# A change to a kernel

A Trainium2 kernel in raw Bass. Each change is traced through the code before it is run; then its result is given, and at the end why.

## The inputs

From the reference program:

~~~python
D_MODEL = 1024
BATCH = 1
SEQ = 256
DEPTH = 2
FOURIER_WIDTH = D_MODEL // 2
FOURIER_GROUPS = 4
CONV_WIDTH = D_MODEL // 2
CONV_KERNEL = 31
HEAD_DIM = 64
N_Q_HEADS = D_MODEL // HEAD_DIM
N_KV_HEADS = N_Q_HEADS // 4
WINDOW = 128
BLOCK = 128
ROPE_THETA = 10000.0
N_EXPERTS = 16
EXPERT_FF = D_MODEL
CAPACITY_FACTOR = 2
EPS = 1e-6
N_EVEN = (DEPTH + 1) // 2
N_ODD = DEPTH // 2
F32 = jnp.float32
D_FF = 2816
Q_BLOCK = 128
N_BRANCH = 3
SB_HEADS = 8
SB_HD = 64
MLA_HEADS = 8
MLA_NOPE = 64
MLA_ROPE = 32
MLA_V = 64
MLA_Q_LORA = 256
MLA_KV_LORA = 128
NSA_HEADS = 8
NSA_GROUPS = 2
NSA_REP = NSA_HEADS // NSA_GROUPS
NSA_HD = 64
CMP_LEN = 32
CMP_STRIDE = 16
CMP_HIDDEN = 128
SLC_LEN = 64
SLC_TOPK = 16
SLC_Q_CHUNK = 64
WIN = 512
FORCE_SCORE = 1e3
NEG_INF = -1e30
SB_W = SB_HEADS * SB_HD
NSA_KV_W = NSA_GROUPS * NSA_HD
N_IN = sum(IN_SIZES)
_drawn_inputs = setup_inputs
def setup_inputs(seed=0):
    out = dict(first_inputs(seed))
    for name, value in second_inputs(seed + 1).items():
        if name != "x":
            out[name + "_2"] = value
    return out
def setup_inputs(seed=0):
    import zlib
    import numpy as np
    out = dict(_drawn_inputs(seed))
    spreads = {}
    factors = {'mix_norm_g': 7.908,
     'ffn_norm_g': 4.654,
     'conv_b': 5.565,
     'conv_ln_g': 8.0,
     'conv_ln_b': 8.0,
     'attn_sink': 8.0,
     'router_b': 8.0,
     'mla_q_norm_2': 8.0,
     'mla_kv_norm_2': 5.108,
     'mla_qk_gain_q_2': 8.0,
     'mla_qk_gain_k_2': 8.0,
     'nsa_q_gain_2': 8.0,
     'nsa_k_gain_2': 8.0}
    for name, (base, spread) in spreads.items():
        noise = np.random.default_rng([zlib.crc32(name.encode()), seed]).standard_normal(out[name].shape)
        drawn = base * np.exp(spread * noise) if base else spread * noise
        out[name] = __import__('jax').numpy.asarray(drawn.astype(out[name].dtype))
    for name, factor in factors.items():
        out[name] = (out[name] * factor).astype(out[name].dtype)
    return out
~~~

## The kernel

This version passes the check below. Parts that the changes do not touch are left out, as marked.

~~~python
import itertools
import math
import numpy as np
import concourse.bass as bass
from concourse import mybir
from concourse.alu_op_type import AluOpType as ALU
F32 = mybir.dt.float32
I32 = mybir.dt.int32
F32R = mybir.dt.float32r
ACT = mybir.ActivationFunctionType
AX = mybir.AxisListType
P = 128
S = 256
TT = S // P
D = 1024
KT = D // P
# ... lines 17 to 27 left out
HD = 64
CMP_N = (S - 32) // 16 + 1
C_SBQ, C_SBK, C_SBV, C_CQ, C_CKV, C_KR = 0, 512, 1024, 1536, 1792, 1920
C_NQ, C_CK, C_CV, C_SK, C_SV, C_WK, C_WV, C_GATE, C_MERGE = 1952, 2464, 2592, 2720, 2848, 2976, 3104, 3232, 3256
SLOT = 2048
# ... lines 33 to 40 left out
class Event:
    def __init__(self, nc, name, keys):
        self.name, self.sem, self.n = name, nc.alloc_semaphore("s_" + name), 0
        self.place = {key if type(key) is tuple else (key,): i + 1 for i, key in enumerate(keys)}
    def at(self, *key):
        key = key[0] if len(key) == 1 and type(key[0]) is tuple else key
        return self.sem, self.place[key]
    def inc(self, *key):
        key = key[0] if len(key) == 1 and type(key[0]) is tuple else key
        self.n += 1
        assert self.place[key] == self.n, (self.name, key, self.place[key], self.n)
        return self.sem, 1
class Line:
    def __init__(self, nc, name):
        self.sem, self.n, self.now = nc.alloc_semaphore("s_own_" + name), 0, None
    def own(self):
        self.n += 1
        self.now = (self.sem, self.n)
        return self.sem, 1
    def ev(self, event, *key):
        step = event.inc(*key)
        self.now = event.at(*key)
        return step
def keys(*dims):
    return list(itertools.product(*[range(d) if type(d) is int else d for d in dims]))
def run(steps):
    for _ in steps:
        pass
# ... lines 69 to 85 left out
def constants():
# ... lines 87 to 121 left out
        ok[:, g, g, :] = valid
# ... lines 123 to 128 stand in the diff
        ("mla_q_norm_2", 4), ("mla_kv_norm_2", 2), ("cmp_pos_k_2", 64), ("cmp_pos_v_2", 64)]
# ... lines 130 to 132 left out
    out, at = {}, 0
# ... lines 134 to 160 left out
    return np.ascontiguousarray(np.concatenate([np.asarray(x[n]).reshape(1, k) for n, k in ROWS], 1))
# ... lines 162 to 180 left out
    return np.ascontiguousarray(np.concatenate([t[name] for name, _ in SPECTRUM], 1), dtype=np.float32)
def build(nc, A, consts, n_col, n_row):
    T, V, C, G, Y = nc.tensor, nc.vector, nc.scalar, nc.gpsimd, nc.sync
# ... lines 184 to 191 left out
    hT = sb("hT", KT, S)
    gates_at = -(-nc.sbuf_base // 32) * 32
# ... lines 194 to 198 left out
    stat = sb("stat", 64)
    off, at = {}, 0
# ... lines 201 to 212 left out
    psum = nc.alloc_psum_tensor("psum", [P, 8, 512], F32)
    arena_r = nc.alloc_sbuf_tensor_at("arena_r", [P, ARENA], F32R, offset=arena_at)
# ... lines 215 to 220 stand in the diff
        return const_sb[:, a:a + n]
# ... lines 222 to 232 left out
    class Room:
        def __init__(self, plain, rounded, size, at=0):
            self.plain, self.rounded, self.size, self.top = plain, rounded, size, at
        def take(self, *shape, rounded=False):
            a, n = self.top, int(np.prod(shape))
            self.top += n
            assert self.top <= self.size, self.top
            return shaped((self.rounded if rounded else self.plain)[:, a:a + n], shape)
    def arena_from(at):
        return Room(arena, arena_r, ARENA, at)
# ... lines 243 to 284 left out
    at_.qT, at_.kT, at_.oT = r.take(8, S), r.take(4, S), r.take(8, S)
# ... lines 286 to 313 left out
    ff.hT = r.take(KT, 2 * S, rounded=True)
# ... lines 315 to 319 left out
    mx = Space()
    a = arena_from(0)
    cut_bufs[("mi", 0)] = cut_bufs[("mi", 1)] = [(a.take(SLOT, rounded=True), a.take(SLOT, rounded=True)) for _ in range(2)]
    mx.hT_high, mx.hT_low = a.take(KT, S, rounded=True), a.take(KT, S, rounded=True)
    a, r = arena_from(0), lent_from(0)
    mx.oT = a.take(3, 4, S)
    mark_o = a.top
    mx.nq, mx.kv = a.take(TT, 512), a.take(TT, 512)
    mx.mla_sums, mx.nsa_sums = a.take(TT, 8), a.take(TT, 8)
    mx.vm = a.take(TT, 8, HD)
    mark_mla = a.top
    mx.mqT, mx.mkT = a.take(8, S), a.take(8, S)
    mark_prep = a.top
    mx.merge, mx.low = r.take(3, TT, D), r.take(TT, 416)
    mx.ckT, mx.cvT = r.take(S), r.take(S)
    mx.gates = r.take(TT, 24)
    mark_sb = r.top
    mx.sqT, mx.skT, mx.sv = r.take(4, S), r.take(4, S), r.take(TT, 512)
    mx.z, mx.sp = r.take(2, 3 * P), r.take(2, 3 * P)
    mx.cT, mx.qm, mx.km = a.take(3, S), a.take(TT, 768), a.take(TT, 8, 96)
    mx.mt1, mx.mt2 = a.take(TT, 8, 16), a.take(TT, 8, 16)
    mx.kv5 = mx.kv.rearrange("p t (a b c) -> p t a b c", a=2, b=2)
# ... lines 342 to 353 stand in the diff
    mx.E, mx.pT = a.take(8, 32), a.take(8, P)
    a, r = arena_from(mark_o), lent_from(3 * TT * D)
    mx.y, mx.prod = a.take(TT, D), a.take(2, 512)
    a = arena_from(mark_mla)
    cut_bufs[("mo", 0)] = cut_bufs[("mo", 1)] = [(a.take(SLOT, rounded=True), a.take(SLOT, rounded=True)) for _ in range(2)]
    mx.oT_high, mx.oT_low = r.take(3, 4, S, rounded=True), r.take(3, 4, S, rounded=True)
    r = lent_from(3 * TT * D)
    mx.yT_high, mx.yT_low = r.take(KT, S, rounded=True), r.take(KT, S, rounded=True)
    class E:
        pass
    E.inputs, E.cols_in = nc.alloc_semaphore("s_inputs"), nc.alloc_semaphore("s_cols_in")
    E.ident_in, E.x_in = nc.alloc_semaphore("s_ident_in"), nc.alloc_semaphore("s_x_in")
    E.cond_a = Event(nc, "cond_silu", keys(1))
    E.cond_v = Event(nc, "cond", ["zero", 0])
    E.mod_half = Event(nc, "mod_products", keys(4, 6, 2))
    E.mod_part = Event(nc, "mod_parts", keys(4, 6))
    E.mod_cols = Event(nc, "mod_columns", [(m, c) for m in range(4) for c in range(2 if m == 2 else 1)])
    E.mod_biased = Event(nc, "mod_biased", [(m, c) for m in range(4) for c in range(2 if m == 2 else 1)])
    E.mod_gate = Event(nc, "mod_gate", [(m, n) for m in (0, 1, 3) for n in range(2)])
    E.gate_out = Event(nc, "gate_rows", [(m, n) for m in (0, 1, 2, 3) for n in range(2)])
    E.spread_v, E.spread_p = Event(nc, "spread_wide", keys(1)), Event(nc, "spread_products", keys(1))
    split_shift, split_gain, routed = (0, 2), (5, 6, 7, 8, 9, 10), (1, 3)
    E.x_new = Event(nc, "x_new", keys(11, (0, "half", 1)))
    E.norm_act = Event(nc, "norm_act", keys(11, ("sqrt0", "x0", "sqrt1", "x1")))
    E.norm_r0 = Event(nc, "norm_r0", keys(11))
    E.norm_dve = Event(nc, "norm_dve", keys(11, ("tail", "r1", "x1")))
    E.hT_pe = Event(nc, "hT_turned", [(u, k) for u in range(11) if u != 4 for k in range(KT)])
    E.hT_act = Event(nc, "hT_act", [(u, k) for u in range(4) for k in range(KT) if k % 2])
    E.hT_high = Event(nc, "hT_high", [(u, k) for u in range(11) if u in split_shift + split_gain for k in range(KT)])
    E.hT_dve = Event(nc, "hT_dve", [(u, k) for u in range(11) if u != 4 for k in range(KT) if u not in routed or k % 2 == 0])
    E.gained = Event(nc, "gained", keys(4))
    E.hT_whole = Event(nc, "hT_whole", [(u, k) for u in (6, 9) for k in (0, 4, 5, 6, 1, 2, 3, 7)])
    E.hT_sum = Event(nc, "hT_sum", [(u, k) for u in split_shift for k in range(0, KT, 2)])
# ... lines 387 to 389 left out
    E.cut_high, E.cut_low = Event(nc, "cut_high", pieces), Event(nc, "cut_low", pieces)
    final = {(st, c, n - 1) for st, c, n in stages if st != "mi"} | {("mo", c, p) for c in range(2) for p in (1, 3, 5)}
    products = {"fc": 6, "at": 6, "ff": FT, "mi": 9, "mo": 0}
    E.cut_used = Event(nc, "cut_multiplied", [(st, c, p) for st, c, n in stages for p in range(products[st], n)
                                              if (st, c, p) not in final])
    E.rows = Event(nc, "rows_product", [(st, c, p, b) for st, c, n in stages for p in range(n) if (st, c, p) in final
                                        for b in range(4)])
    E.fc_pe = Event(nc, "fc_pe", ["gate0", "gate1", "value0", "value1", "taps", ("f", 0), ("f", 1), "ahead", ("f", 2), ("f", 3), *[("back", j) for j in range(4)],
                                    "mean"] + [("ch", g) for g in range(4)] + ["var"] + [("seq", g) for g in range(4)])
    E.fc_act = Event(nc, "fc_act", [("sig", n) for n in range(TT)] + ["w", "wx"] + [("uf", n) for n in range(4)] +
                     [("conv", n) for n in range(4)] + [("mid", g) for g in range(4)] + [("std", 0)] + [("yf", g) for g in range(4)] +
                     [(s, n) for n in range(4) for s in ("silu", "yc")])
    E.fc_dve = Event(nc, "fc_dve", [("glu", n) for n in range(TT)] + ["gw"] +
# ... lines 403 to 409 stand in the diff
    E.at_turn = Event(nc, "at_turned", keys(12))
    E.at_even, E.at_odd = Event(nc, "at_even", keys(6)), Event(nc, "at_odd", keys(6))
    E.at_o_high, E.at_o_low = Event(nc, "at_o_high", keys(4)), Event(nc, "at_o_low", keys(4))
    E.rt_pe = Event(nc, "router_pe", keys(2, ["logits", "turn", "aff", "slots"] + [("first", n) for n in range(4)] + ["ret"] +
                                          [("gather", k) for k in range(KT)]))
    E.rt_dve = Event(nc, "router_dve", keys(2, [("xn_low", 0), ("xn_low", 1), "logits", "max", "aff", "slots", "slot_tok", "sel0",
                                                "sel"] + [("first", n) for n in (0, 2)] + ["gated", "ret"] +
                                            [("xg", k) for k in (0, 2, 4, 6)]))
    E.rt_act = Event(nc, "router_act", keys(2, [("xn_high", 0), ("xn_high", 1), "exp"] + [("first", n) for n in (1, 3)] +
                                            [("xg", k) for k in (1, 3, 5, 7)]))
# ... lines 420 to 438 left out
    E.probs = Event(nc, "probs", keys(n_unit))
# ... lines 440 to 446 stand in the diff
    E.filled = Event(nc, "filled", keys(2, 8, TT))
# ... lines 448 to 453 left out
    E.ml_pe = Event(nc, "mla_pe", keys(2, [("c", k) for k in range(3)] + [("q", n) for n in range(4)] +
                                       [("kv", n) for n in range(4)] + [("qT", h) for h in range(8)] + [("kT", h) for h in range(8)]))
    E.ml_act = Event(nc, "mla_act", keys(2, ["sqrt"] + [("v", n) for n in range(4)] + ["q_sqrt"] +
                                         [("qT", h) for h in range(1, 8, 2)] + ["k_sqrt"] + [("kT", h) for h in range(1, 8, 2)]))
# ... lines 458 to 466 stand in the diff
    E.cs_pe = Event(nc, "cmp_scores", keys(2, TT, ("s", "turn", "o")))
# ... lines 468 to 476 left out
    got = {}
# ... lines 478 to 499 left out
    def quad_piece(w, kp):
        rows = w[kp // 2 * 512:(kp // 2 + 1) * 512, :].rearrange("(p k) n -> p (k n)", p=P)
        return lambda s: s[:, 0:2 * D], rows[:, kp % 2 * 2 * D:(kp % 2 + 1) * 2 * D]
    def cols_chunk(w, c0, n, nk=KT, at=0):
        return (lambda s: s[:, at:at + nk * n].rearrange("p (k n) -> p k n", k=nk),
                w[:, c0:c0 + n].rearrange("(k p) n -> p k n", p=P))
    def half_chunk(w, h, c0, n):
        return (lambda s: s[:, 0:4 * n].rearrange("p (k n) -> p k n", k=4),
                w[h * 512:(h + 1) * 512, c0:c0 + n].rearrange("(k p) n -> p k n", p=P))
    at_chunks = [2, 0, 1]
# ... lines 510 to 516 stand in the diff
            n = turn[0]
            turn[0] = (n + 1) % turn[1]
            if owner[n] is not None:
                Y.wait_ge(*owner[n])
            for view, src in pieces:
                Y.dma_start(view(ring_sb[:, n, :]), src).then_inc(slot_sem[n], 16)
                landed[n] += 16
            owner[n] = freed
            got[name] = (ring_sb[:, n, :], slot_sem[n], landed[n])
# ... lines 526 to 530 left out
        def piece(st, c, p, *pieces):
            load((st, c, p), E.cut_low.at(st, c, p, 1), *pieces)
# ... lines 533 to 550 left out
        def swiglu(call, wi, wo):
            for f in range(FT):
                piece("ff", call, f, cols_chunk(wi, f * P, P), cols_chunk(wi, D_FF + f * P, P, at=KT * P))
            for k0 in range(0, FT, 2):
                piece("ff", call, FT + k0 // 2, rows_piece(wo, k0, 2))
        def fill_loads(layer, i):
# ... lines 557 to 587 stand in the diff
                    piece("mo", layer, 2 * i + h, rows_piece(A[name][layer], 2 * h, 2))
            for i in range(4):
                piece("mo", layer, 6 + i, rows_piece(A["w_out_2"][layer], 2 * i, 2))
        Y.dma_start(col_sb[:, :], A["cols"]).then_inc(E.cols_in, 16)
        Y.dma_start(const_sb[:, 0:2 * P], A["consts"][:, 0:2 * P]).then_inc(E.ident_in, 16)
        modulation(0, 0, 4)
        Y.dma_start(x[:, :, :], A["x"].rearrange("a (t p) d -> p (a t) d", p=P)).then_inc(E.x_in, 16)
# ... lines 595 to 639 left out
    def tensor_program():
        def mm(out, lhsT, rhs, start, stop, **kw):
            return T.matmul(out, lhsT, rhs, start=start, stop=stop, **kw)
        def tp(out, in_):
            k = in_.shape[0]
            return T.transpose(out, in_, ident[0:k, 0:k])
# ... lines 646 to 651 left out
        def stay_busy(n, bank):
            for _ in range(n):
                mm(psum[:, bank, :], busy_r[:, 0:P], busy_r[:, :], True, True)
# ... lines 655 to 1123 left out
        def mla_prepare(l):
# ... lines 1125 to 1154 left out
            for v, dst, ready in ((mx.qm, "qT", "q"), (mx.km.rearrange("p t h d -> p t (h d)"), "kT", "k")):
# ... lines 1156 to 1163 left out
                for h in range(8):
# ... lines 1165 to 1167 left out
                    i.then_inc(*E.ml_pe.inc(l, (dst, h)))
                    left[turn] = E.ml_act.at(l, (dst, h)) if h % 2 else E.ml_dve.at(l, (dst, h))
                    turn += 1
# ... lines 1171 to 1199 stand in the diff
                    yield
# ... lines 1201 to 1203 left out
            T.wait_ge(*E.ns_dve.at(l, "roped"))
            for k in range(KT):
                if k >= 3:
                    T.wait_ge(*(E.ns_act.at(l, ("T", k - 3)) if (k - 3) % 2 else E.ns_dve.at(l, ("T", k - 3))))
                for t in range(TT):
# ... lines 1209 to 1218 stand in the diff
                for h in range(8):
# ... lines 1220 to 1239 left out
        def mixer(l):
            u = norm_of_mix[l]
            high, low = mx.hT_high, mx.hT_low
            to_hT(u)
            for n in range(10):
# ... lines 1245 to 1249 left out
                if n >= 4:
                    T.wait_ge(*(E.mi_act.at(l, ("f", n - 4)) if n % 2 else E.mi_dve.at(l, ("f", n - 4))))
                elif n:
                    T.wait_ge(*E.hT_whole.at(u, 3 + n))
                for k in range(KT):
                    if n == 0:
                        T.wait_ge(*E.hT_dve.at(u, k))
                        if k == 4:
                            T.wait_ge(*E.cut_low.at("mi", l, 0, 1))
# ... lines 1259 to 1265 stand in the diff
                    for k in range(4):
                        for t in range(TT):
                            tok = slice(t * P, (t + 1) * P)
# ... lines 1269 to 1282 stand in the diff
            def fillers():
                for n in range(8):
                    slots = [got["fill", l, n, s] for s in range(2)]
                    for t in range(TT):
                        if n + t:
                            T.wait_ge(*(E.filled.at(l, n, 0) if t else E.filled.at(l, n - 1, 1)))
                        for s, (slot, *landed) in enumerate(slots):
                            if t == 0:
                                T.wait_ge(*landed)
# ... lines 1292 to 1297 left out
                                    yield
# ... lines 1299 to 1305 stand in the diff
                yield from compressed(l)
# ... lines 1307 to 1311 left out
            T.wait_ge(*E.ml_act.at(l, ("kT", 7)))
            T.wait_ge(*E.ml_dve.at(l, ("kT", 6)))
# ... lines 1314 to 1373 left out
    def scalar_program():
        def af(out, a, f, **kw):
            return C.activation(out, a, f, **kw)
        def cut(st, c, p, half=None, freed=None):
            slot, *landed = got[st, c, p]
            part = slice(0, SLOT) if half is None else slice(half * SLOT // 2, (half + 1) * SLOT // 2)
# ... lines 1380 to 1574 left out
        def attention(units, base, score_banks=((0, 1), (2, 3)), turn_banks=(4, 5), out_bank=6, bufs=None, late=None, after=None):
# ... lines 1576 to 1584 left out
            def back(u, n):
# ... lines 1586 to 1588 left out
                for kt in range(u["keys"]):
                    C.wait_ge(*E.turned.at(base + n, kt))
                    src = psum[:, turn_banks[kt % len(turn_banks)], :].rearrange("p (j c) -> p j c", j=4)
# ... lines 1592 to 1606 left out
        def windowed():
            high, low = mix_parts
# ... lines 1609 to 1616 left out
            def turned(i, b):
                k = at_turns[i]
                C.wait_ge(*E.at_turn.at(i))
                dst = at_.qT[:, k, :] if k < 8 else at_.kT[:, k - 8, :]
# ... lines 1621 to 1663 left out
        def stick_breaking(l):
            for n in range(4):
# ... lines 1666 to 1674 left out
                if n < 3:
                    C.preload_act_table(ACT.Softplus)
                yield
# ... lines 1678 to 1683 stand in the diff
                turn = 4 + n
                C.wait_ge(*E.ml_dve.at(l, ("k", n)))
                src = psum[:, 4 + turn % 3, :].rearrange("p (h d) -> p h d", d=P)
                af(mx.vm[:, n // 2, 4 * (n % 2):4 * (n % 2) + 4, :], src[:, :, HD:P], ACT.Copy).then_inc(*act.ev(E.ml_act, l, ("v", n)))
            yield
            turn = 8
            for name, dst, key in (("q", mx.mqT, "qT"), ("k", mx.mkT, "kT")):
                yield
                C.wait_ge(*E.ml_dve.at(l, name + "_var"))
                af(mx.mla_sums, mx.mla_sums, ACT.Sqrt).then_inc(*act.ev(E.ml_act, l, name + "_sqrt"))
# ... lines 1694 to 1696 left out
                for h in range(8):
                    if h % 2:
                        C.wait_ge(*E.ml_pe.at(l, (key, h)))
                        af(dst[0:96, h, :], psum[0:96, 4 + turn % 3, 0:S], ACT.Copy).then_inc(*act.ev(E.ml_act, l, (key, h)))
                    turn += 1
# ... lines 1702 to 1716 stand in the diff
                C.wait_ge(*E.ns_dve.at(l, ("var", n)))
                sums = mx.nsa_sums[:, :, 0:heads]
                af(sums, sums, ACT.Sqrt).then_inc(*act.ev(E.ns_act, l, ("sqrt", n)))
# ... lines 1720 to 1724 left out
            for k in range(1, KT, 2):
                C.wait_ge(*E.ns_pe.at(l, k))
                dst = mx.qT[:, k, :] if k < 4 else mx.kT[:, k - 4, :]
# ... lines 1728 to 1736 left out
        def mixer(l):
# ... lines 1738 to 1741 left out
            for n in range(10):
# ... lines 1743 to 1745 left out
                    continue
# ... lines 1747 to 1761 stand in the diff
                    for t in range(TT):
# ... lines 1763 to 1766 left out
                        dst = (mx.nq, mx.kv)[n][:, t, :] if n < 2 else mx.merge[:, (n - 2) // 2, t, n % 2 * 512:(n % 2 + 1) * 512]
                        af(dst, psum[:, 7, :], ACT.Copy).then_inc(*act.ev(E.filled, l, n, t))
# ... lines 1769 to 1775 stand in the diff
                yield from compressed(l)
# ... lines 1777 to 1781 left out
            def o_high(br):
                af(mx.oT_high[:, br], mx.oT[:, br], ACT.Copy).then_inc(*act.ev(E.o_high, l, br))
# ... lines 1784 to 1826 left out
    def vector_program():
# ... lines 1828 to 1835 left out
        def cp(out, a):
            return V.tensor_copy(out, a)
# ... lines 1838 to 1842 left out
        def cut(st, c, p, half=None):
            slot = got[st, c, p][0]
            high, low = parts(st, c, p)
            part = slice(0, SLOT) if half is None else slice(half * SLOT // 2, (half + 1) * SLOT // 2)
# ... lines 1847 to 2159 left out
        def windowed():
# ... lines 2161 to 2218 left out
            def o_low(hg):
                part = slice(2 * hg, 2 * hg + 2)
# ... lines 2221 to 2228 left out
        def swiglu(call, norm, layer):
# ... lines 2230 to 2240 left out
            for f in range(FT):
# ... lines 2242 to 2244 left out
                src = psum[:, 4 + 2 * (f % 2):6 + 2 * (f % 2), :].rearrange("p b (a s) -> p b s a", a=2)
# ... lines 2246 to 2273 left out
        def stick_breaking(l):
            for n in range(4):
# ... lines 2276 to 2285 left out
                cp(mx.oT[:, 0, n, :], psum[:, 2, 0:S]).then_inc(*dve.ev(E.sb_o, l, n))
        def mla_prepare(l):
# ... lines 2288 to 2290 left out
            V.wait_ge(*E.mi_act.at(l, ("t", 1)))
            V.wait_ge(*dve.now)
            for j, (a, n_) in enumerate(two):
                alone(tt(tmp[:, :, 0:n_], mx.low[:, :, a:a + n_], mx.low[:, :, a:a + n_], ALU.mult))
# ... lines 2295 to 2300 stand in the diff
                i = tt(mx.low[:, :, a:a + n_], mx.low[:, :, a:a + n_], deep(sums[:, :, j], n_), ALU.mult)
            i.then_inc(*dve.ev(E.ml_dve, l, "low"))
            yield
            for k in range(3):
                V.wait_ge(*E.ml_pe.at(l, ("c", k)))
                g = col("mla_q_norm_2", l * 2 + k, 1) if k < 2 else col("mla_kv_norm_2", l, 1)
                ts(mx.cT[:, k, :], psum[:, 4 + k, 0:S], g).then_inc(*dve.ev(E.ml_dve, l, ("c", k)))
            for n in range(4):
                V.wait_ge(*E.ml_pe.at(l, ("q", n)))
                cp(mx.qm[:, n // 2, n % 2 * 384:(n % 2 + 1) * 384], psum[:, 4 + n % 3, 0:384]).then_inc(*dve.ev(E.ml_dve, l, ("q", n)))
            yield
            for n in range(4):
                V.wait_ge(*E.ml_pe.at(l, ("kv", n)))
                src = psum[:, 4 + (4 + n) % 3, :].rearrange("p (h d) -> p h d", d=P)
# ... lines 2315 to 2321 left out
            for v, gname, dst, name, key in ((mx.qm, "mla_qk_gain_q_2", mx.mqT, "q", "qT"),
# ... lines 2323 to 2334 left out
                for h in range(8):
                    if h % 2 == 0:
                        V.wait_ge(*E.ml_pe.at(l, (key, h)))
                        cp(dst[0:96, h, :], psum[0:96, 4 + turn % 3, 0:S]).then_inc(*dve.ev(E.ml_dve, l, (key, h)))
                    turn += 1
# ... lines 2340 to 2347 stand in the diff
                        view = src[o:o + 64, 16 * half:16 * half + 240].rearrange("p (n i) -> p i n", i=16)
                        pos = col(pe_name, l * 32 + half * 16, 16)[o:o + 64]
                        i = tt(mx.TB[o:o + 64, half * 16:(half + 1) * 16, g, 0:CMP_N], view,
                               pos.unsqueeze(2).broadcast_to([64, 16, CMP_N]), ALU.add)
                        if g + half < 2:
# ... lines 2353 to 2370 stand in the diff
            alone(tt(kc, kc, row("nsa_k_gain_2", l * HD, HD)[0:32], ALU.mult))
            alone(rope(rr[:, 0:32], rr[:, 32:64], kc[:, 0:32], kc[:, 32:64], K("cos_cmp")[0:32], K("sin_cmp")[0:32],
# ... lines 2373 to 2386 stand in the diff
            for t in range(TT):
                v4 = mx.nq[:, t, :].rearrange("p (h d) -> p h d", d=HD)
# ... lines 2389 to 2398 left out
                if t:
                    i.then_inc(*dve.ev(E.ns_dve, l, "roped"))
                yield
            for k in range(0, KT, 2):
# ... lines 2403 to 2408 stand in the diff
            ok = K("cmp_ok").rearrange("p (t g n) -> p t g n", t=TT, g=2)
            add = K("cmp_add").rearrange("p (t g n) -> p t g n", t=TT, g=2)
# ... lines 2411 to 2436 left out
        def mixer(l):
# ... lines 2438 to 2443 left out
            for n in range(10):
                if n % 2 == 0:
                    next(pieces)
                    if n == 0:
                        whole_hT(u, scale, (1, 2, 3, 7))
# ... lines 2449 to 2466 stand in the diff
            weave(iter(()), 0, (attention(mla_units, 8 + 12 * l, [(0, 1)], [2], 3, mx.bufs), STEPS_B[1]), (nsa_all(), STEPS_B[2]))
# ... lines 2468 to 2513 left out
        V.wait_ge(*landed)
        V.wait_ge(*E.norm_act.at(4, "x0"))
        tt(x[:, 0, :], xn[:, 0, :], slot[:, 0:D], ALU.mult).then_inc(*dve.ev(E.x_new, 4, 0))
        for key, at, half in (("half", E.norm_act.at(4, "x1"), slice(0, 512)), (1, E.norm_dve.at(4, "x1"), slice(512, D))):
            V.wait_ge(*at)
            tt(x[:, 1, half], xn[:, 1, half], slot[:, half], ALU.mult).then_inc(*dve.ev(E.x_new, 4, key))
        for layer in range(2):
            swiglu(2 * layer, "ffn1_norm_2", layer)
# ... lines 2522 to 2530 stand in the diff
    vector_program()
# ... lines 2532 to 2546 left out
def declare(nc, arrays):
    A = {}
    for n, a in arrays.items():
        A[n] = nc.dram_tensor("in_" + n, a.shape, mybir.dt.from_np(a.dtype), kind="ExternalInput").ap()
    A["out"] = nc.dram_tensor("out_dram", (1, S, D), F32, kind="ExternalOutput").ap()
    return A
def kernel(**inputs):
# ... lines 2554 to 2557 left out
    A = declare(nc, arrays)
# ... lines 2559 to 2561 left out
~~~

## The check

Each version is built for the chip and then run in the instruction-level simulator with its race detector on. The run must end, and the outputs must be finite and agree with the reference within bounds. A version can fail by a data race, a semaphore race, a deadlock, NaN or inf, wrong values, a read of memory that it has not written, or a refusal by the build. The simulator fills memory that was never written with NaN and refuses most reads of bytes that still belong to an earlier tile.

## Change 1, to the kernel above

~~~diff
--- before.py
+++ after.py
@@ -123,6 +123,7 @@
     ok = ok.reshape(S, 64)
     c["cmp_ok"] = _tiles(ok)
     c["cmp_add"] = _tiles(np.where(ok > 0, 0.0, NEG))
+    c["stack"] = np.tile(np.eye(32), (4, 1))
     return {k: np.ascontiguousarray(v, dtype=np.float32) for k, v in c.items()}
 COLS = [("c", 8), ("mix_norm_g", 16), ("ffn_norm_g", 16), ("ada_b", 96), ("conv_b", 4),
         ("conv_ln_g", 4), ("conv_ln_b", 4), ("ffn1_norm_2", 16), ("mix_norm_2", 16), ("ffn2_norm_2", 16),
@@ -215,6 +216,8 @@
     xn_r = nc.alloc_sbuf_tensor_at("xn_r", [P, TT, D], F32R, offset=xn_at)
     lent_r = nc.alloc_sbuf_tensor_at("lent_r", [P, LENT * SLOT], F32R, offset=ring_at + (N_SLOT - LENT) * SLOT * 4)
     busy_r = nc.alloc_sbuf_tensor_at("busy_r", [P, 512], F32R, offset=gates_at)
+    EARLY = 2 * D - 512
+    early_f = nc.alloc_sbuf_tensor_at("early_f", [P, EARLY], F32, offset=gates_at + 512 * 4)
     lent_f = ring_sb[:, N_SLOT - LENT:, :].rearrange("p n c -> p (n c)")
     def K(name):
         a, n = off[name]
@@ -342,12 +345,12 @@
     r = lent_from(mark_sb)
     mx.bufs = [(r.take(4, S), r.take(2, 4, P), r.take(32)) for _ in range(2)]
     a = arena_from(mark_prep)
-    mx.kc, mx.vc, mx.kcT = a.take(HD), a.take(HD), a.take(32)
     mx.qT, mx.kT = a.take(4, S), a.take(4, S)
     mark_nsa = a.top
-    mx.TB, mx.hsb, mx.hTs = a.take(32, 2, 16), a.take(P), a.take(32)
-    mx.ct1, mx.ct2, mx.rr = a.take(32), a.take(32), a.take(HD)
-    a = arena_from(mark_nsa)
+    e = Room(early_f, None, EARLY)
+    mx.TB, mx.hsb, mx.hTs = e.take(32, 2, 16), e.take(P), e.take(2, 32)
+    mx.kc, mx.vc, mx.kcT = e.take(HD), e.take(HD), e.take(32)
+    mx.ct1, mx.ct2, mx.rr = e.take(32), e.take(32), e.take(HD)
     mx.qn, mx.kd = a.take(TT, 512), a.take(TT, 4, 2, HD)
     mx.nt1, mx.nt2 = a.take(8, 32), a.take(8, 32)
     a = arena_from(mark_nsa)
@@ -403,7 +406,7 @@
                      [("cen", 0), ("sq", 0), ("var", 0)] + [("norm", n) for n in range(4)] + [("yf", g) for g in range(4)] +
                      [("yc", n) for n in range(4)])
     E.spectrum_in = nc.alloc_semaphore("s_spectrum_in")
-    E.zeroed = Event(nc, "pool_zeroed", [("TB", 0), ("TB", 1)])
+    E.zeroed = Event(nc, "pool_zeroed", ["TB"])
     E.qkv = Event(nc, "qkv", keys(6))
     E.at_dve = Event(nc, "at_dve", ["ang", "abs"] + [(s, n) for n in range(3) for s in ("raw", "rope")])
     E.at_act = Event(nc, "at_act", ["sin", "cos"])
@@ -440,7 +443,7 @@
     E.turned, E.probs_T = Event(nc, "probs_turned", unit_parts), Event(nc, "probs_T", unit_parts)
     E.pv = Event(nc, "pv", keys(n_unit))
     E.o_out = Event(nc, "o_out", keys(n_unit))
-    E.mi_pe = Event(nc, "mi_pe", keys(2, [("f", n) for n in range(10)] + [("t", n) for n in range(4)] + ["gates"]))
+    E.mi_pe = Event(nc, "mi_pe", keys(2, [("f", n) for n in range(10)] + [("t", n) for n in range(4)]))
     E.mi_act = Event(nc, "mi_act", keys(2, [("f", n) for n in range(1, 10, 2)] + [("t", n) for n in range(2)] + ["gates"]))
     E.mi_dve = Event(nc, "mi_dve", keys(2, [("f", n) for n in range(0, 10, 2)] + [("t", n) for n in range(2)]))
     E.fill = Event(nc, "fill", keys(2, 8, TT, 2))
@@ -458,9 +461,9 @@
     E.ml_dve = Event(nc, "mla_dve", keys(2, ["var", "low", ("c", 0), ("c", 1), ("c", 2)] + [("q", n) for n in range(4)] +
                                          [("k", n) for n in range(4)] + ["q_var", "q"] + [("qT", h) for h in range(0, 8, 2)] +
                                          ["k_var", "k"] + [("kT", h) for h in range(0, 8, 2)]))
-    E.cm_pe = Event(nc, "cmp_pe", keys(2, [(s, c) for c in range(2) for s in ("h0", "h1", "turn", "out")] + ["kcT"]))
-    E.cm_act = Event(nc, "cmp_act", keys(2, [("gelu", 0), ("gelu", 1), "sqrt"]))
-    E.cm_dve = Event(nc, "cmp_dve", keys(2, [(s, c) for c in range(2) for s in ("TB", "hT", "out")] + ["var", "dup", "kcT"]))
+    E.cm_pe = Event(nc, "cmp_pe", keys(2, [(s, c) for c in range(2) for s in ("h0", "h1", "turn")] + ["out", "kcT"]))
+    E.cm_act = Event(nc, "cmp_act", keys(2, [(s, c) for c in range(2) for s in ("hsb", "gelu")] + ["sqrt"]))
+    E.cm_dve = Event(nc, "cmp_dve", keys(2, [("TB", 0), ("TB", 1), "out", "var", "dup", "kcT"]))
     E.ns_act = Event(nc, "nsa_act", keys(2, [("sqrt", n) for n in range(3)] + [("T", k) for k in (1, 3, 5, 7)]))
     E.ns_dve = Event(nc, "nsa_dve", keys(2, [("var", n) for n in range(3)] + ["roped"] + [("T", k) for k in (0, 2, 4, 6)]))
     E.ns_pe = Event(nc, "nsa_pe", keys(2, KT))
@@ -510,7 +513,8 @@
     at_turns = [8, 9, 10, 11, 0, 1, 2, 3, 4, 5, 6, 7]
     fill_cols = [C_NQ, C_SK] + [C_MERGE + br * D + n * 512 for br in range(3) for n in range(2)]
     mi_features = [C_SBQ, C_SBQ + 256, C_SBK, C_SBK + 256, C_CK]
-    mi_tokens = [(C_SBV, 512), (C_CQ, 416)]
+    mi_tokens = [(C_SBV, 512), (C_CQ, 440)]
+    LOW_W, GATE_W = 416, 24
     def sync_program():
         turn, landed, owner = [0, N_SLOT], [0] * N_SLOT, [None] * N_SLOT
         def load(name, freed, *pieces):
@@ -557,31 +561,33 @@
             for h in range(2):
                 load(("fill", layer, i, h), E.fill.at(layer, i, 1, h), half_chunk(A["w_in_2"][layer], h, fill_cols[i], 512))
         def compress_loads(layer, c):
-            w1, w2 = (("cmp_wk1_2", "cmp_wk2_2"), ("cmp_wv1_2", "cmp_wv2_2"))[c]
+            w1 = ("cmp_wk1_2", "cmp_wv1_2")[c]
             for part in range(2):
                 src = A[w1][layer, part * D:(part + 1) * D, :].rearrange("(i d) h -> d i h", d=HD)
                 load(("cmp1", layer, c, part), E.cm_pe.at(layer, (f"h{part}", c)),
                      (lambda s: s[0:64, :].rearrange("p (i h) -> p i h", i=16), src),
                      (lambda s: s[64:128, :].rearrange("p (i h) -> p i h", i=16), src))
-            load(("cmp2", layer, c), E.cm_pe.at(layer, ("out", c)), (lambda s: s[:, 0:HD], A[w2][layer]))
+        def low_and_gates(w, h):
+            width, rows = LOW_W + GATE_W, w[h * 512:(h + 1) * 512, :]
+            return [(lambda s, a=a, n=n: s[:, 0:4 * width].rearrange("p (k n) -> p k n", k=4)[:, :, a:a + n],
+                     rows[:, c0:c0 + n].rearrange("(k p) n -> p k n", p=P)) for a, c0, n in ((0, C_CQ, LOW_W), (LOW_W, C_GATE, GATE_W))]
         def mixer(layer):
             w = A["w_in_2"][layer]
             for i, c0 in enumerate(mi_features):
                 piece("mi", layer, i, cols_chunk(w, c0, 2 * P))
-            for i, (c0, n) in enumerate(mi_tokens):
-                for h in range(2):
-                    piece("mi", layer, 5 + 2 * i + h, half_chunk(w, h, c0, n))
-            load(("gates", layer), E.mi_pe.at(layer, "gates"), cols_chunk(w, C_GATE, 24))
+            for h in range(2):
+                piece("mi", layer, 5 + h, half_chunk(w, h, C_SBV, 512))
+                compress_loads(layer, h)
+            for h in range(2):
+                piece("mi", layer, 7 + h, *low_and_gates(w, h))
+            load(("uq", layer), E.ml_pe.at(layer, ("q", 3)),
+                 (lambda s: s[:, 0:1536].rearrange("p (k n) -> p k n", k=2), A["mla_w_uq_2"][layer].rearrange("(k p) n -> p k n", p=P)),
+                 (lambda s: s[:, 1536:1536 + HD], A["cmp_wk2_2"][layer]),
+                 (lambda s: s[:, 1536 + HD:1536 + 2 * HD], A["cmp_wv2_2"][layer]))
             fill_loads(layer, 0)
-            load(("uq", layer), E.ml_pe.at(layer, ("q", 3)),
-                 (lambda s: s[:, 0:1536].rearrange("p (k n) -> p k n", k=2), A["mla_w_uq_2"][layer].rearrange("(k p) n -> p k n", p=P)))
             load(("ukv", layer), E.ml_pe.at(layer, ("kv", 3)), (lambda s: s[:, 0:D], A["mla_w_ukv_2"][layer]))
             fill_loads(layer, 1)
-            fill_loads(layer, 2)
-            compress_loads(layer, 0)
-            fill_loads(layer, 3)
-            compress_loads(layer, 1)
-            for i in range(4, 8):
+            for i in range(2, 8):
                 fill_loads(layer, i)
             for i, name in enumerate(("proj_sb_2", "proj_mla_2", "proj_nsa_2")):
                 for h in range(2):
@@ -1171,29 +1177,29 @@
                     if h % 3 == 2:
                         yield
         def compress(l):
+            yield
             for c in range(2):
-                yield
                 T.wait_ge(*E.cm_dve.at(l, ("TB", c)))
                 for part in range(2):
                     slot, *landed = got["cmp1", l, c, part]
                     T.wait_ge(*landed)
                     for n in range(16):
-                        ii = part * 16 + n
-                        i = mm(psum[0:32, 4, 0:P], mx.TB[:, ii].rearrange("p g n -> p (g n)"), slot[:, n * P:(n + 1) * P],
-                               ii == 0, ii == 31)
+                        ii, j = part * 16 + n, n % 4
+                        i = mm(psum[32 * j:32 * j + 32, 6, 0:P], mx.TB[:, ii].rearrange("p g n -> p (g n)"),
+                               slot[:, n * P:(n + 1) * P], ii < 4, ii >= 28, tile_position=(0, 32 * j))
                     i.then_inc(*E.cm_pe.inc(l, (f"h{part}", c)))
                 yield
-                T.wait_ge(*E.cm_act.at(l, ("gelu", c)))
-                tp(psum[:, 5, 0:32], mx.hsb[0:32, :]).then_inc(*E.cm_pe.inc(l, ("turn", c)))
-                yield
-                slot, *landed = got["cmp2", l, c]
-                T.wait_ge(*landed)
-                T.wait_ge(*E.cm_dve.at(l, ("hT", c)))
-                mm(psum[0:32, 6, 0:HD], mx.hTs, slot[:, 0:HD], True, True).then_inc(*E.cm_pe.inc(l, ("out", c)))
+                T.wait_ge(*E.cm_act.at(l, ("hsb", c)))
+                mm(psum[:, 7, c * 32:(c + 1) * 32], mx.hsb, K("stack"), True, True).then_inc(*E.cm_pe.inc(l, ("turn", c)))
             yield
-            stay_busy(6, 5)
-            T.wait_ge(*E.cm_dve.at(l, "dup"))
-            tp(psum[:, 5, 0:32], mx.hsb[0:32, :]).then_inc(*E.cm_pe.inc(l, "kcT"))
+            slot, *landed = got["uq", l]
+            T.wait_ge(*landed)
+            T.wait_ge(*E.cm_act.at(l, ("gelu", 1)))
+            for c in range(2):
+                at = 1536 + c * HD
+                i = mm(psum[0:32, 7, (1 + c) * HD:(2 + c) * HD], mx.hTs[:, c, :], slot[:, at:at + HD], True, True)
+            i.then_inc(*E.cm_pe.inc(l, "out"))
+            yield
         def nsa_prepare(l):
             for _ in range(3):
                 for _ in range(4):
@@ -1209,10 +1215,13 @@
                     src = mx.qn[:, t, k * P:(k + 1) * P] if k < 4 else mx.kd[:, t, k - 4].rearrange("p a d -> p (a d)")
                     i = tp(psum[:, 4 + k % 3, t * P:(t + 1) * P], src)
                 i.then_inc(*E.ns_pe.inc(l, k))
+            T.wait_ge(*E.ns_act.at(l, ("T", 5)))
+            T.wait_ge(*E.cm_dve.at(l, "dup"))
+            tp(psum[:, 6, 0:32], mx.hsb[0:32, :]).then_inc(*E.cm_pe.inc(l, "kcT"))
             yield
         def compressed(l):
             T.wait_ge(*E.ns_act.at(l, ("T", 7)))
-            T.wait_ge(*E.ns_dve.at(l, ("T", 6)))
+            T.wait_ge(*E.cm_dve.at(l, "kcT"))
             for t in range(TT):
                 if t:
                     T.wait_ge(*E.cs_dve.at(l, t - 1, "pT"))
@@ -1259,7 +1268,8 @@
                     i = mm3(psum[:, b, 0:S], cut_part("mi", l, p, (k * 2 + f) * P, P), (high[:, k, :], low[:, k, :]),
                             k == 0, k == KT - 1)
                 i.then_inc(*E.mi_pe.inc(l, ("f", n)))
-            T.wait_ge(*E.hT_whole.at(u, KT - 1))
+            squeezed = compress(l)
+            next(squeezed)
             for i2, (c0, width) in enumerate(mi_tokens):
                 for h in range(2):
                     T.wait_ge(*E.cut_low.at("mi", l, 5 + 2 * i2 + h, 1))
@@ -1269,14 +1279,9 @@
                             i = mm3(psum[:, 2 * i2 + t, 0:width], (high[:, 4 * h + k, tok], low[:, 4 * h + k, tok]),
                                     cut_part("mi", l, 5 + 2 * i2 + h, k * width, width), h + k == 0, h * 4 + k == KT - 1)
                     i.then_inc(*E.mi_pe.inc(l, ("t", 2 * i2 + h)))
-            slot, *landed = got["gates", l]
-            T.wait_ge(*landed)
-            T.wait_ge(*E.mi_dve.at(l, ("f", 8)))
-            for t in range(TT):
-                for k in range(KT):
-                    i = mm(psum[:, 4, t * 24:t * 24 + 24], hT[:, k, t * P:(t + 1) * P], slot[:, k * 24:(k + 1) * 24],
-                           k == 0, k == KT - 1)
-            i.then_inc(*E.mi_pe.inc(l, "gates"))
+                    next(squeezed)
+            T.wait_ge(*E.hT_whole.at(u, KT - 1))
+            T.wait_ge(*E.cm_dve.at(l, "out"))
             T.wait_ge(*E.mi_act.at(l, "gates"))
             T.wait_ge(*E.mi_dve.at(l, ("t", 1)))
             filled = [0]
@@ -1299,7 +1304,6 @@
                         filled[0] += 1
                         yield
             def nsa_all():
-                yield from compress(l)
                 while filled[0] < 2 * TT:
                     next(fill)
                 yield from nsa_prepare(l)
@@ -1678,6 +1682,8 @@
         def mla_prepare(l):
             C.wait_ge(*E.ml_dve.at(l, "var"))
             af(mx.mla_sums[:, :, 0:2], mx.mla_sums[:, :, 0:2], ACT.Sqrt).then_inc(*act.ev(E.ml_act, l, "sqrt"))
+            C.wait_ge(*E.cm_dve.at(l, "var"))
+            af(stat[0:32, 0:1], stat[0:32, 0:1], ACT.Sqrt).then_inc(*act.ev(E.cm_act, l, "sqrt"))
             yield
             yield
             for n in range(4):
@@ -1702,15 +1708,18 @@
                     if h % 3 == 2:
                         yield
         def compress(l):
-            for c in range(2):
-                yield
+            def summed(c):
                 C.wait_ge(*E.cm_pe.at(l, ("h1", c)))
-                af(mx.hsb[0:32, :], psum[0:32, 4, 0:P], ACT.Gelu_apprx_tanh).then_inc(*act.ev(E.cm_act, l, ("gelu", c)))
-                yield
-                yield
+                af(mx.hsb, psum[:, 6, 0:P], ACT.Copy).then_inc(*act.ev(E.cm_act, l, ("hsb", c)))
+            def gelu(c):
+                C.wait_ge(*E.cm_pe.at(l, ("turn", c)))
+                af(mx.hTs[:, c, :], psum[:, 7, c * 32:(c + 1) * 32], ACT.Gelu_apprx_tanh).then_inc(*act.ev(E.cm_act, l, ("gelu", c)))
+            summed(0)
             yield
-            C.wait_ge(*E.cm_dve.at(l, "var"))
-            af(stat[0:32, 0:1], stat[0:32, 0:1], ACT.Sqrt).then_inc(*act.ev(E.cm_act, l, "sqrt"))
+            gelu(0)
+            summed(1)
+            gelu(1)
+            yield
         def nsa_prepare(l):
             for n, heads in ((0, 8), (1, 2), (2, 2)):
                 yield
@@ -1747,15 +1756,19 @@
                 dst, sc = (mx.sqT[:, n, :], HD ** -0.5) if n < 4 else (mx.skT[:, n - 4, :], 1.0) if n < 8 else (mx.cvT, 1.0)
                 C.wait_ge(*E.mi_pe.at(l, ("f", n)))
                 af(dst, psum[:, 4 + n % 4, 0:S], ACT.Copy, scale=sc).then_inc(*act.ev(E.mi_act, l, ("f", n)))
-            for i2, (c0, width) in enumerate(mi_tokens):
+            C.preload_act_table(ACT.Gelu_apprx_tanh)
+            squeezed = compress(l)
+            for i2 in range(2):
                 next(pieces)
                 next(pieces)
+                next(squeezed)
+                if i2:
+                    C.preload_act_table(ACT.Sigmoid)
                 C.wait_ge(*E.mi_pe.at(l, ("t", 2 * i2 + 1)))
-                dst = (mx.sv, mx.low)[i2][:, 1, :]
-                af(dst, psum[:, 2 * i2 + 1, 0:width], ACT.Copy).then_inc(*act.ev(E.mi_act, l, ("t", i2)))
-            C.preload_act_table(ACT.Sigmoid)
-            C.wait_ge(*E.mi_pe.at(l, "gates"))
-            af(mx.gates, psum[:, 4, 0:48].rearrange("p (t n) -> p t n", t=TT), ACT.Sigmoid).then_inc(*act.ev(E.mi_act, l, "gates"))
+                dst, width = ((mx.sv, 512), (mx.low, LOW_W))[i2]
+                af(dst[:, 1, :], psum[:, 2 * i2 + 1, 0:width], ACT.Copy).then_inc(*act.ev(E.mi_act, l, ("t", i2)))
+            C.wait_ge(*E.mi_dve.at(l, ("t", 1)))
+            af(mx.gates, psum[:, 2:4, LOW_W:LOW_W + GATE_W], ACT.Sigmoid).then_inc(*act.ev(E.mi_act, l, "gates"))
             filled = [0]
             def fillers():
                 for n in range(8):
@@ -1769,7 +1782,6 @@
                         filled[0] += 1
                         yield
             def nsa_all():
-                yield from compress(l)
                 while filled[0] < 2 * TT:
                     next(fill)
                 yield from nsa_prepare(l)
@@ -2295,6 +2307,7 @@
                 alone(red(sums[:, :, j], tmp[:, :, 0:n_], ALU.add))
                 i = ts(sums[:, :, j], sums[:, :, j], 1.0 / n_, EPS, ALU.mult, ALU.add)
             i.then_inc(*dve.ev(E.ml_dve, l, "var"))
+            squeezed_var(l)
             V.wait_ge(*E.ml_act.at(l, "sqrt"))
             alone(V.reciprocal(sums[:, :, 0:2], sums[:, :, 0:2]))
             for j, (a, n_) in enumerate(two):
@@ -2340,8 +2353,13 @@
                     if h % 3 == 2:
                         yield
         def compress(l):
-            for c, (src, pe_name, dst) in enumerate(((mx.ckT, "cmp_pos_k_2", mx.kc), (mx.cvT, "cmp_pos_v_2", mx.vc))):
-                V.wait_ge(*(E.cm_pe.at(l, ("h1", 0)) if c else E.zeroed.at("TB", l)))
+            for c, (src, pe_name) in enumerate(((mx.ckT, "cmp_pos_k_2"), (mx.cvT, "cmp_pos_v_2"))):
+                if c:
+                    V.wait_ge(*E.mi_act.at(l, ("f", 9)))
+                    V.wait_ge(*E.cm_pe.at(l, ("h1", 0)))
+                else:
+                    V.wait_ge(*dve.now)
+                    V.wait_ge(*E.zeroed.at("TB"))
                 for g in range(2):
                     o = 64 * g
                     for half in range(2):
@@ -2353,18 +2371,16 @@
                             i.then_inc(*dve.own())
                 i.then_inc(*dve.ev(E.cm_dve, l, ("TB", c)))
                 yield
-                yield
-                V.wait_ge(*E.cm_pe.at(l, ("turn", c)))
-                cp(mx.hTs, psum[:, 5, 0:32]).then_inc(*dve.ev(E.cm_dve, l, ("hT", c)))
-                yield
-                V.wait_ge(*E.cm_pe.at(l, ("out", c)))
-                cp(dst[0:32, :], psum[0:32, 6, 0:HD]).then_inc(*dve.ev(E.cm_dve, l, ("out", c)))
-            yield
+            V.wait_ge(*E.cm_pe.at(l, "out"))
+            cp(mx.kc[0:32, :], psum[0:32, 7, HD:2 * HD])
+            cp(mx.vc[0:32, :], psum[0:32, 7, 2 * HD:3 * HD]).then_inc(*dve.ev(E.cm_dve, l, "out"))
+        def squeezed_var(l):
             kc, rr = mx.kc[0:32, :], mx.rr[0:32, :]
-            V.wait_ge(*dve.now)
             alone(tt(rr, kc, kc, ALU.mult))
             alone(red(stat[0:32, 0:1], rr, ALU.add))
             ts(stat[0:32, 0:1], stat[0:32, 0:1], 1.0 / HD, EPS, ALU.mult, ALU.add).then_inc(*dve.ev(E.cm_dve, l, "var"))
+        def squeezed_key(l):
+            kc, rr = mx.kc[0:32, :], mx.rr[0:32, :]
             V.wait_ge(*E.cm_act.at(l, "sqrt"))
             alone(V.reciprocal(stat[0:32, 0:1], stat[0:32, 0:1]))
             alone(ts(kc, kc, stat[0:32, 0:1]))
@@ -2373,14 +2389,13 @@
                        mx.ct1[0:32], mx.ct2[0:32]))
             dup = mx.hsb[0:32, :].rearrange("p (a d) -> p a d", a=2)
             cp(dup, wide(rr, 2)).then_inc(*dve.ev(E.cm_dve, l, "dup"))
-            V.wait_ge(*E.cm_pe.at(l, "kcT"))
-            cp(mx.kcT, psum[:, 5, 0:32]).then_inc(*dve.ev(E.cm_dve, l, "kcT"))
         def nsa_prepare(l):
             tmp = xn[:, :, 0:512]
             V.wait_ge(*E.filled.at(l, 1, 1))
             cos, sin = (K(n).rearrange("p (t d) -> p t d", t=TT) for n in ("cos64", "sin64"))
             yield from head_norm(mx.nq, 8, HD, row("nsa_q_gain_2", l * HD, HD), mx.nsa_sums, tmp, (E.ns_dve, l, ("var", 0)),
                                  E.ns_act.at(l, ("sqrt", 0)))
+            squeezed_key(l)
             for br in range(2):
                 yield from head_norm(mx.kv5[:, :, br, 0, :], 2, HD, row("nsa_k_gain_2", l * HD, HD), mx.nsa_sums[:, :, 0:2],
                                      tmp[:, :, 0:P], (E.ns_dve, l, ("var", 1 + br)), E.ns_act.at(l, ("sqrt", 1 + br)))
@@ -2403,6 +2418,8 @@
                 V.wait_ge(*E.ns_pe.at(l, k))
                 dst = mx.qT[:, k, :] if k < 4 else mx.kT[:, k - 4, :]
                 cp(dst, psum[:, 4 + k % 3, 0:S]).then_inc(*dve.ev(E.ns_dve, l, ("T", k)))
+            V.wait_ge(*E.cm_pe.at(l, "kcT"))
+            cp(mx.kcT, psum[:, 6, 0:32]).then_inc(*dve.ev(E.cm_dve, l, "kcT"))
             yield
         def compressed(l):
             E4 = mx.E.rearrange("p (b a) n -> p b a n", b=2)
@@ -2449,18 +2466,21 @@
                     dst, sc = (mx.sqT[:, n, :], HD ** -0.5) if n < 4 else (mx.skT[:, n - 4, :], 1.0) if n < 8 else (mx.ckT, 1.0)
                     V.wait_ge(*E.mi_pe.at(l, ("f", n)))
                     ts(dst, psum[:, 4 + n % 4, 0:S], sc).then_inc(*dve.ev(E.mi_dve, l, ("f", n)))
-            for i2, (c0, width) in enumerate(mi_tokens):
+            squeezed = compress(l)
+            next(squeezed)
+            for i2 in range(2):
                 next(pieces)
                 next(pieces)
+                if i2 == 0:
+                    next(squeezed)
                 V.wait_ge(*E.mi_pe.at(l, ("t", 2 * i2 + 1)))
-                dst = (mx.sv, mx.low)[i2][:, 0, :]
-                cp(dst, psum[:, 2 * i2, 0:width]).then_inc(*dve.ev(E.mi_dve, l, ("t", i2)))
+                dst, width = ((mx.sv, 512), (mx.low, LOW_W))[i2]
+                cp(dst[:, 0, :], psum[:, 2 * i2, 0:width]).then_inc(*dve.ev(E.mi_dve, l, ("t", i2)))
+            run(squeezed)
             def nsa_all():
-                yield from compress(l)
                 yield from nsa_prepare(l)
                 yield from compressed(l)
             mla = mla_prepare(l)
-            V.wait_ge(*E.mi_pe.at(l, "gates"))
             next(mla)
             weave(iter(()), 0, (stick_breaking(l), STEPS_A[1]), (mla, STEPS_A[2]))
             V.wait_ge(*E.ml_act.at(l, ("kT", 7)))
@@ -2522,9 +2542,8 @@
             mixer(layer)
             swiglu(2 * layer + 1, "ffn2_norm_2", layer)
     def gpsimd_program():
-        for l in range(2):
-            G.wait_ge(*E.ml_pe.at(l, ("kT", 7)))
-            G.memset(mx.TB, 0.0).then_inc(*E.zeroed.inc("TB", l))
+        G.wait_ge(*E.x_new.at(3, 1))
+        G.memset(mx.TB, 0.0).then_inc(*E.zeroed.inc("TB"))
     sync_program()
     tensor_program()
     scalar_program()
~~~

### Trace

1. Hunks in order.
- A constant `stack`, 128×32, is added.
- `early_f` is a new alias at `gates_at + 2048` bytes, 1536 fp32 wide.
- TB, hsb, hTs (now 2×32), kc, vc, kcT, ct1, ct2 and rr move from the arena into `early_f`.
- Events: `zeroed` has one key; `mi_pe` loses "gates"; the `cm_*` keys are reordered.
- The second `mi_tokens` width goes from 416 to 440.
- Sync: the `cmp1` loads move between "mi" pieces, wk2/wv2 ride in the "uq" slot, and the gate columns join pieces 7 and 8.
- PE `compress`: column-tiled sums in bank 6, a `stack` matmul and "out" in bank 7. The kcT transpose moves to bank 6 in `nsa_prepare`.
- PE `mixer` interleaves `compress` with the token pieces and drops the gates matmul.
- ACT: the cm sqrt moves into `mla_prepare`, `summed`/`gelu` are new, and the sigmoid reads banks 2:4.
- DVE: `compress` is split into three functions, and one "gates" wait is removed.
- GpSimd zeroes TB once.

2. Space and operands. `early_f` takes 1024+128+64+64+64+32+32+32+64 = 1504 ≤ 1536. The "uq" slot takes 1536+128 = 1664 ≤ 2048, and pieces 7 and 8 take 4×440 = 1760. The output `psum[32*j:32*j+32, 6]` starts where `tile_position=(0, 32*j)` points, which the Trainium skill, TensorE: Matmul & The Clock Gate, requires. `ii < 4` gives each quadrant j one start, at ii = j. The Trainium skill, PSUM — Partial Sum Buffer, makes groups in different quadrants of a bank independent, so the four sums are sound. `hsb.T @ stack` gives [128, 32], summing four partials per row and transposing.

3. Event order. PE increments h0,h1,turn for c=0, then c=1, then out, then kcT. ACT gives hsb0, gelu0, hsb1, gelu1, sqrt. DVE gives TB0, TB1, out, var, dup, kcT. All match their key lists. PE calls `next(squeezed)` five times against yields: start, after h(0), after h(1), after turn1, after out; five fit.

4. Deadlock? PE order: t0, h(0), t1, turn0, h(1), t2, turn1, t3, out. ACT order: cut5, cut6, cut7, summed0, t-copy0, cut8, gelu0, summed1, gelu1. DVE order: cut5, TB0, cut6, cut7, TB1, t-copy0, cut8, t-copy1, out.
- TB1 waits h1(0), which needs t0 (cut5) and TB0; both precede it on DVE.
- h(1) needs TB1; t2 needs cut7, which on ACT precedes gelu0, so it does not depend on h(1).
- turn1 needs summed1, which needs gelu0 and h(1), both available.
- Loads run p5, cmp(0)×2, p6, cmp(1)×2, p7, p8, uq. ACT cut6 needs p6 landed, whose ring owner is earlier than or equal to items freed by cut5 or h(0), neither needing cut6. "uq" needs an owner freed no later than h(1) or cut8. The ring size is left out; no cycle appears in the printed lines. The waits inside `cut` are also left out.

5. Bank 6. Its last feature user is n=6, read by DVE ("f",6). PE waits TB0, incremented later on DVE after `V.wait_ge(*dve.now)`, so that read is complete. For h(1) overwriting bank 6 after ACT summed0: PE waited ("hsb",0) before turn0, which closes it. summed1 overwrites hsb, which turn0 read; it waits ("h1",1), a later matmul, and matmuls complete in order. ACT gelu0 waits turn0 as well.

6. Bank 7 before turn0. The last feature user is n=7, read by ACT ("f",7). PE waits ("hsb",0), a later ACT increment; ACT's queue is strict FIFO, so that read is covered.

7. Does turn1 collide with gelu0? turn1 writes columns 32:64 while gelu0 reads 0:32 of bank 7. turn1 waits ("hsb",1), which ACT issues after gelu0, so the order holds. "out" waits ("gelu",1). The fillers reuse bank 7 after `T.wait_ge(*E.cm_dve.at(l, "out"))`; that increment sits on the second copy, which follows the kc copy in DVE's FIFO. The later `mla_prepare` use of bank 6 follows on PE after gelu1, hence after summed1.

8. Banks 2 and 3. Piece i2=1 writes banks 2 and 3, columns 0:440. The sigmoid reads both banks after `C.wait_ge(*E.mi_dve.at(l, ("t", 1)))`, so DVE has left bank 2. PE still waits `mi_act` "gates" before reusing them. DVE's next PSUM access after t-copy1 is bank 7, a different bank. `mx.low` stays 416 wide, and both copies use `LOW_W`.

9. Is the kc read in `squeezed_var` ordered after its write? The old code had `V.wait_ge(*dve.now)` after the copies; that line is removed. `cp(mx.kc...)` carries no increment, while the vc copy sets `dve.now` to "out". `run(squeezed)` comes directly before `next(mla)`, and `mla_prepare` holds `V.wait_ge(*dve.now)` at its start, which waits "out". That wait precedes `squeezed_var`, and the kc copy is ahead of the vc copy in the same queue. Its write to `stat[0:32, 0:1]` is followed by ACT's sqrt after a wait on "var". Lines 2288 to 2290 are left out.

10. `stat[0:32, 0:1]` now lives from `mla_prepare` through stick-breaking, MLA preparation and the first `head_norm` until `squeezed_key`. Does anything else write it in between? `head_norm` gets `mla_sums` and `nsa_sums`, and attention has `mx.bufs` with a 32-wide part. The MLA attention is woven with `nsa_all`, as it formerly was with `compress`. The stick-breaking bodies are left out, so no writer can be shown.

11. Late kcT transpose into bank 6. In `nsa_prepare` bank 4+k%3 = 6 for k = 2 and 5. k=5 waited ("T",2) from DVE; the new line waits ACT ("T",5) and "dup". DVE copies kcT after ("T",6), so the replaced wait in `compressed` on "kcT" also covers ("T",6). `dup` overwrites hsb[0:32], read by turn1; DVE waited "out", a later matmul. Layer 1's summed0 overwrites hsb long after the kcT transpose, through the PE chain.

12. The alias. `early_f` lies behind `busy_r`, inside the region named `gates_at`, presumably 2·D wide. `gate_out` covers modulations m = 0..3, and the memset waits `x_new.at(3, 1)`. Norms 5 to 10 are `split_gain`, with no gate event for them, so the gates serve only the first network. Does every reader of those bytes finish before x_new(3,1)? The gate readers are left out; the printed keys are consistent with x_new 3 being the last gated update. DVE waits `zeroed` before writing TB. The other tiles are written after chains that pass through TB0. TB's zero blocks and column 15 are never rewritten, since nothing else aliases them now, so one memset serves both layers. Layer 1's TB0 follows PE's layer-0 reads through `mi_pe` ("f",8).

13. Removed waits. DVE's "gates" wait guarded no printed bank access. The `hT_whole` wait moves to before the fillers, which are the remaining readers of `hT`; the token matmuls use `high` and `low`. TB1 gains a wait on ("f",9) for cvT, and TB0 waits `dve.now` for ckT.

14. No printed line shows a fault. The riskiest new access is the GpSimd memset over the gate region, closed by `G.wait_ge(*E.x_new.at(3, 1))`; next is the kc read, closed by `V.wait_ge(*dve.now)` in `mla_prepare`. A race in omitted code remains possible, but the forecast is a pass.

Verdict before the run: it passes the check (chance of passing: 66 in 100).

### Result

The version passed the check. It also gave the right result on a Trainium2 chip.

## Why change 1 passed

A near version failed with a data race:

~~~text
PsumBankConflict: PSUM bank conflict (core 0): PE WRITE(psum) and the earlier Activation READ(psum) both use PSUM bank 7, partitions 0-31, and nothing orders them: the earlier instruction is Activation instruction #378 and engine PE is only synchronized with Activation instructions through #377.
Prior Instruction I-13172 : ACT Activation wait:S[s_cmp_pe]>=6 out=[dt.float32@early_f_53_set+1184:[[1536, 128], [1, 32]]] in=[dt.float32@psum_set+3616:[[4096, 128], [1, 32]], 0, 1, 0] func=ActivationFunctionType.Gelu_apprx_tanh  update:S[s_cmp_act]++1
[cut]
~~~

From that version to this one:

~~~diff
--- before.py
+++ after.py
@@ -1195,6 +1195,6 @@
             slot, *landed = got["uq", l]
             T.wait_ge(*landed)
+            T.wait_ge(*E.cm_act.at(l, ("gelu", 1)))
             for c in range(2):
-                T.wait_ge(*E.cm_act.at(l, ("gelu", c)))
                 at = 1536 + c * HD
                 i = mm(psum[0:32, 7, (1 + c) * HD:(2 + c) * HD], mx.hTs[:, c, :], slot[:, at:at + HD], True, True)
@@ -1216,6 +1216,7 @@
                     i = tp(psum[:, 4 + k % 3, t * P:(t + 1) * P], src)
                 i.then_inc(*E.ns_pe.inc(l, k))
+            T.wait_ge(*E.ns_act.at(l, ("T", 5)))
             T.wait_ge(*E.cm_dve.at(l, "dup"))
-            tp(psum[:, 5, S:S + 32], mx.hsb[0:32, :]).then_inc(*E.cm_pe.inc(l, "kcT"))
+            tp(psum[:, 6, 0:32], mx.hsb[0:32, :]).then_inc(*E.cm_pe.inc(l, "kcT"))
             yield
         def compressed(l):
@@ -1767,4 +1768,5 @@
                 dst, width = ((mx.sv, 512), (mx.low, LOW_W))[i2]
                 af(dst[:, 1, :], psum[:, 2 * i2 + 1, 0:width], ACT.Copy).then_inc(*act.ev(E.mi_act, l, ("t", i2)))
+            C.wait_ge(*E.mi_dve.at(l, ("t", 1)))
             af(mx.gates, psum[:, 2:4, LOW_W:LOW_W + GATE_W], ACT.Sigmoid).then_inc(*act.ev(E.mi_act, l, "gates"))
             filled = [0]
@@ -2418,5 +2420,5 @@
                 cp(dst, psum[:, 4 + k % 3, 0:S]).then_inc(*dve.ev(E.ns_dve, l, ("T", k)))
             V.wait_ge(*E.cm_pe.at(l, "kcT"))
-            cp(mx.kcT, psum[:, 5, S:S + 32]).then_inc(*dve.ev(E.cm_dve, l, "kcT"))
+            cp(mx.kcT, psum[:, 6, 0:32]).then_inc(*dve.ev(E.cm_dve, l, "kcT"))
             yield
         def compressed(l):
~~~

The tightest place is PSUM bank 7 in `compress`. The `stack` matmuls write columns 0:32 and 32:64, ScalarE's `gelu(c)` reads them, and the "out" matmuls write columns 64:128 and 128:192 on partitions 0-31. The Trainium skill, PSUM — Partial Sum Buffer, states the rule: two engines on one bank and quadrant collide even at disjoint columns, and colliding reads mostly return wrong data. The message checks the same rule.

The protecting line is `T.wait_ge(*E.cm_act.at(l, ("gelu", 1)))`, placed before `for c in range(2):`. Both "out" matmuls then start only after the last ScalarE read of the bank.

The near version waited inside the loop on `("gelu", c)`, so the c = 0 matmul was ordered behind `gelu(0)` and, through the wait of the second `stack` matmul on `("hsb", 1)`, behind `summed(1)`, but not behind `gelu(1)`. The earlier instruction in the message, I-13172, is `gelu(1)` of layer 0. It waits `s_cmp_pe>=6`, the place of ("turn", 1). It reads PSUM offset 3616 = 7×512+32 and writes `early_f` offset 1184 = 1024+128+32, which is `hTs[:, 1, :]`. The PE write is cut from the message, but the code fixes it. PE is synchronized through #377, the instruction just before `gelu(1)`, which is `summed(1)`. The one PE write to bank 7 after the matmul of ("turn", 1) and before a wait on `("gelu", 1)` is the c = 0 "out" matmul into `psum[0:32, 7, HD:2 * HD]`, matching partitions 0-31. That the near version can collide on a chip, if the two accesses overlap in time, follows from the skill page; no chip run of it is shown.

The trace in hindsight. Step 7 decided it: `"out" waits ("gelu",1)` names the wait whose hoisting removes the reported conflict; the other lines that differ concern banks 2, 3, 5 and 6. The sums 1504, 1664 and 1760 and the five `next(squeezed)` calls recount correctly. Step 4 rested on the unprinted ring size and the waits inside `cut`. Step 10 rested on unprinted writers of `stat`. Step 12 guessed the gate region's width ("presumably 2·D wide") and its last reader. The pass with the race detector on settles those doubts for the simulated run: no deadlock, no overwrite of `stat`, no race on the alias. Step 14 ranked the memset as riskiest; the near run puts the break in bank 7.

To carry over. When several small matmul outputs are packed at different columns of one PSUM bank, check that each write waits for the last read of that bank and quadrant by another engine. A wait only on the producer of that matmul's own operand is not enough unless it also covers that last read.
